# A change to a kernel

A Trainium2 kernel in raw Bass. Each change is traced through the code before it is run; then its result is given, and at the end why.

## The inputs

From the reference program:

~~~python
D_MODEL = 1024
BATCH = 1
SEQ = 256
DEPTH = 2
CHUNK = 64
Q_BLOCK = 128
N_A_LAYERS = DEPTH // 2
N_B_LAYERS = DEPTH - N_A_LAYERS
SSM_GROUP = 16
SSM_GROUPS = D_MODEL // SSM_GROUP
SSM_STATE = 64
DT_MIN = 0.001
DT_MAX = 0.1
N_HEADS = 16
QK_NOPE_DIM = 64
QK_ROPE_DIM = 32
V_HEAD_DIM = 64
Q_LORA_RANK = 256
KV_LORA_RANK = 256
ROPE_THETA = 10000.0
ATTN_SCALE = 1.0 / math.sqrt(QK_NOPE_DIM + QK_ROPE_DIM)
D_FF = ((8 * D_MODEL + 3 * 256 - 1) // (3 * 256)) * 256
EPS = 1e-6
HEAD_DIM = 64
MEM_LEN = 256
MEM_HEADS = 4
MEM_W = MEM_HEADS * HEAD_DIM
MIX_W = D_MODEL
BR_W = MIX_W - MEM_W
A_HEADS = BR_W // HEAD_DIM
B_HEADS = BR_W // (2 * HEAD_DIM)
LORA_W = 64
LORA_A = 64
N_A = DEPTH // 2
N_B = DEPTH - N_A
A_SHIFT = 3 * BR_W + LORA_W + LORA_A
A_IN = A_SHIFT + BR_W + 2 * MEM_W
B_IN = 2 * BR_W + 2 * MEM_W
NORM_EPS = 1e-6
LNX_EPS = 64e-5
_drawn_inputs = setup_inputs
def setup_inputs(seed=0):
    out = dict(first_inputs(seed))
    for name, value in second_inputs(seed + 1).items():
        if name != "x":
            out[name + "_2"] = value
    return out
def setup_inputs(seed=0):
    import zlib
    import numpy as np
    out = dict(_drawn_inputs(seed))
    spreads = {}
    factors = {'norm1_g': 7.839,
     'norm2_g': 2.709,
     's5_lam_re': 200.0,
     's5_b_glu': 8.0,
     'kv_ada_b': 3.423,
     'kv_norm_g': 8.0,
     'kv_a_norm_g': 8.0,
     'k_nope_norm_g': 8.0,
     'k_rope_norm_g': 8.0,
     'mla_q_norm_g': 8.0,
     'mla_q_nope_norm_g': 8.0,
     'mla_q_rope_norm_g': 8.0,
     'mem_norm_2': 8.0,
     'a_lnx_b_2': 22.008,
     'b_lam_k1_2': 25.53,
     'post_norm_2': 2.799,
     'a_w2_2': 8.0,
     'a_a0_2': 8.0,
     'a_a2_2': 3.308,
     'a_k_k_2': 8.0,
     'a_k_a_2': 8.0,
     'a_r_k_2': 2.908,
     'a_lnx_w_2': 8.0,
     'kv_norm_2': 8.0,
     'b_lam_q2_2': 2.921,
     'b_lam_k2_2': 32.109,
     'b_subln_2': 22.161}
    for name, (base, spread) in spreads.items():
        noise = np.random.default_rng([zlib.crc32(name.encode()), seed]).standard_normal(out[name].shape)
        drawn = base * np.exp(spread * noise) if base else spread * noise
        out[name] = __import__('jax').numpy.asarray(drawn.astype(out[name].dtype))
    for name, factor in factors.items():
        out[name] = (out[name] * factor).astype(out[name].dtype)
    return out
~~~

## The kernel

This version passes the check below. Parts that the changes do not touch are left out, as marked.

~~~python
from contextlib import ExitStack
import math
import numpy as np
import concourse.bass as bass
from concourse import mybir
F32 = mybir.dt.float32
I32 = mybir.dt.int32
ALU = mybir.AluOpType
ACT = mybir.ActivationFunctionType
AX_X = mybir.AxisListType.X
P = 128
T = 256
D = 1024
KC = D // P
FF = 2816
# ... lines 16 to 21 left out
BJ = 8
# ... lines 23 to 30 left out
MW = 256
# ... lines 32 to 36 left out
HB = 6
# ... lines 38 to 44 left out
RING = 4
PANEL = 2048
ARING = 2
EARLY = 20
WIDE = 20
HALF = 1024
ARENA = 30168
# ... lines 52 to 73 left out
    half = (p[:, None] // 64) == (p[None, :] // 64)
# ... lines 75 to 102 left out
        hi, lo = t[None, :], row[:, None]
# ... lines 104 to 108 left out
    bias = np.zeros((P, HB, 2, T), np.float32)
# ... lines 110 to 114 left out
    at, cols = {}, 0
    for n, a in parts.items():
        at[n] = (cols, a.shape[1])
        cols += a.shape[1]
    return at, np.concatenate([np.asarray(a, np.float32) for a in parts.values()], axis=1)
CONST_AT, CONSTANTS = shape_constants()
# ... lines 121 to 134 left out
    at, counts = {}, []
# ... lines 136 to 142 left out
def blocks_kernel(nc, a, constants, out):
    ctx = ExitStack()
    with ctx:
# ... lines 146 to 152 left out
        gains = sb("gains", 8 * KC)
# ... lines 154 to 158 left out
        aring = sb("aring", ARING * PANEL)
        acc = sb("acc", PANEL)
        arena = sb("arena", ARENA)
# ... lines 162 to 165 left out
        def done(name):
            if name not in sems:
                sems[name] = ctx.enter_context(nc.semaphore(name))
            return sems[name]
        filled = [done(f"bank{b}_filled") for b in range(8)]
        emptied = [done(f"bank{b}_emptied") for b in range(8)]
        panel_landed = [done(f"panel{i}_landed") for i in range(2 * RING)]
# ... lines 173 to 183 left out
            def step(self):
                self.n += 1
                self.last = (done(self.name), self.n)
                return done(self.name), 1
            def signals(self, name):
                made[name] = made.get(name, 0) + 1
                self.last = (done(name), made[name])
                return done(name), 1
            def empties(self, key):
                b, n = use[key]
                self.last = (emptied[b], n)
                return emptied[b], 1
        def next_bank(key, pool="a"):
            b = POOLS[pool][turns[pool] % len(POOLS[pool])]
            turns[pool] += 1
            n = bank_uses[b]
            bank_uses[b] += 1
            use[key] = (b, n + 1)
            return emptied[b], n
        def fills(key):
            return filled[use[key][0]], 1
        def filled_at(key):
            b, n = use[key]
            return filled[b], n
        def emptied_at(key):
            b, n = use[key]
            return emptied[b], n
        def bank_of(key):
            return psum[:, use[key][0], :]
        def chunk_bank(key):
            return bank_of(key)[:, 0:NBR * CR].rearrange("p (i t) -> p i t", t=CR)
        def carve(base, n):
            return arena[:, base:base + n]
# ... lines 217 to 219 left out
        ident, ones, half = con("ident"), con("ones"), con("half")
        VEC_AT, VEC_N = vector_rows()
# ... lines 222 to 225 left out
        def cols(name, j, k):
            i, r, _ = VEC_AT[name]
            return vec[:, i * P + r + j:i * P + r + j + k]
        def ada_cols(layer, which):
            if layer == "kv":
                return ada[:, 96 + which * 8:96 + which * 8 + 8]
            return ada[:, layer * 48 + which * 8:layer * 48 + which * 8 + 8]
        ADA_BLOCKS = [(0, 0, PANEL), (0, PANEL, PANEL), (0, 2 * PANEL, HALF), (0, 2 * PANEL + HALF, HALF),
                      (1, 0, PANEL), ("kv", 0, PANEL), (1, PANEL, PANEL), (1, 2 * PANEL, PANEL)]
        ADA_PANELS = [(blk, ks) for blk, (_, _, n) in enumerate(ADA_BLOCKS)
# ... lines 236 to 238 left out
        xT3 = xT[:, :].rearrange("p (k t) -> p k t", t=T)
        hT3 = hT[:, :].rearrange("p (k t) -> p k t", t=T)
# ... lines 241 to 299 left out
        def ada_slot(i):
            if i < WIDE:
                return ADA_SLOTS[i], ADA_SLOTS[:i + 1].count(ADA_SLOTS[i])
            slot = i % ARING
            earlier = ADA_SLOTS.count(slot)
            return slot, earlier + (i - WIDE) // ARING + 1
        def ada_here(i):
            slot, turn_ = ada_slot(i)
# ... lines 308 to 318 left out
        def ada_taken(i):
            blk, ks = ADA_PANELS[i]
# ... lines 321 to 325 left out
        class Carver:
            def __init__(self, base=0):
                self.o = base
            def __call__(self, n):
                self.o += n
                assert self.o <= ARENA, self.o
                return carve(self.o - n, n)
        NGU = FF // P
        NDN = NGU // 2
        hid = carve(ARENA - FF // P * T, FF // P * T).rearrange("p (n t) -> p n t", t=T)
        m1 = Carver(2 * (2 * T + 2 * MW))
        h2 = m1(KC * T).rearrange("p (k t) -> p k t", t=T)
        raw_h = carve(m1.o - KC * T, KC * (T + 1)).rearrange("p (k t) -> p k t", t=T + 1)
        raw_a = aring[:, 0:KC * T].rearrange("p (k t) -> p k t", t=T)
        pair_sum = stat[:, :].rearrange("p (m t) -> p m t", t=T)[:, 0:4:3, :]
        square_sum = stat[:, 0:T]
        root_cols, rstd_cols = stat[:, T:T + 2], stat[:, T + 4:T + 6]
# ... lines 343 to 348 stand in the diff
        k_tok1, q_tok1 = [m1(2 * H1 * DQK).rearrange("p (b h n) -> p b h n", b=2, n=DQK) for _ in range(2)]
        v1 = m1(2 * D).rearrange("p (b n) -> p b n", n=D)
        HEADS_AT = m1.o
        qh = m1(H1 * T).rearrange("p (h t) -> p h t", t=T)
        kh = m1(H1 * T).rearrange("p (h t) -> p h t", t=T)
# ... lines 354 to 359 stand in the diff
        pos_f = m1(2)
        turned = m1(2 * H1 * DR).rearrange("p (m h n) -> p m h n", m=2, n=DR)
# ... lines 362 to 437 left out
        PLAN, at = [], 0
# ... lines 439 to 463 left out
        HEAD_LAG = 2
# ... lines 465 to 467 left out
        weights = []
        def in_columns(name, w, n_cols, order=None):
            rows_ = w.rearrange("(k p) n -> p k n", p=P)
# ... lines 471 to 477 stand in the diff
                if j < NDN:
                    for w in (wg, wu):
# ... lines 480 to 486 left out
        for ks in (slice(0, KVA_SPLIT), slice(KVA_SPLIT, KC)):
# ... lines 488 to 509 left out
        places += [carve(HEADS_AT + i * PANEL, PANEL) for i in range(RING)]
        order = list(range(2 * RING))
# ... lines 512 to 518 stand in the diff
            place.append(p)
            turn.append(len(uses[p]) + 1)
            before.append(uses[p][-1] if uses[p] else None)
            uses[p].append(i)
# ... lines 523 to 528 stand in the diff
        for blk, ks in ADA_PANELS:
            layer, at, n = ADA_BLOCKS[blk]
            ada_source.append(ada_w[layer][:, ks[0]:ks[-1] + 1, at:at + n])
        block = ctx.enter_context(nc.Block())
        @block.tensor
        def _(eng):
            pe = Program("tensor")
            def mm(dst, w, x, first=True, last=True):
                return eng.matmul(dst, w, x, start=first, stop=last)
            def panel():
                i = taken[0]
                taken[0] += 1
                return slot(i), (panel_landed[place[i]], 16 * turn[i])
# ... lines 542 to 798 left out
            def mean_of_sum(key, pool="a"):
                eng.wait_ge(*next_bank(key, pool))
                eng.wait_ge(done("square_sums"), SUMS.index(key) + 1)
                mm(bank_of(key)[:, 0:T], ones, square_sum).then_inc(*fills(key))
            def mean_columns(key, direct=(), pool="a"):
                eng.wait_ge(*next_bank(key, pool))
                ps = bank_of(key)
                for x, (sig, n, src) in enumerate((*direct, ("square_sums", SUMS.index(key) + 1, square_sum))):
                    eng.wait_ge(done(sig), n)
                    for b in range(2):
                        last = eng.matmul(ps[:, b:b + 1], src[:, b * P:(b + 1) * P], ones[:, 0:1],
                                          start=x == 0 and b == 0, stop=x == len(direct), skip_group_check=True)
                last.then_inc(*fills(key))
            def spread_rstd(key):
                eng.wait_ge(done("rstd_columns"), COLUMN_NORMS.index(key) + 1)
                ps = bank_of(key)
                for b in range(2):
                    last = mm(ps[:, T + b * P:T + (b + 1) * P], rstd_cols[:, b:b + 1].to_broadcast([P, P]), ident)
                last.then_inc(*pe.signals("rstd_spread"))
            def project(name, x, n_cols, chunks=KC, ready=None, pool="a", order=None):
                order = order or range((n_cols + 255) // 256)
                for i in order:
                    m = min(256, n_cols - 256 * i)
                    w, landed = panel()
                    eng.wait_ge(*landed)
# ... lines 824 to 826 left out
                    for j in range(m // P):
                        for k in range(chunks):
                            if ready and i == order[0] and j == 0:
# ... lines 830 to 835 stand in the diff
                def down(j):
                    w, landed = panel()
                    eng.wait_ge(*landed)
                    for kk in range(2):
# ... lines 840 to 843 left out
                        for c in range(KC):
# ... lines 845 to 847 left out
                            if j == NDN - 1 and kk == 1 and c % 2:
                                last.then_inc(*fills(("dn", l, c // 2)))
                    if j < NDN - 1:
                        last.then_inc(*pe.signals("down_used"))
                for j in range(NDN):
                    g, landed = panel()
                    eng.wait_ge(*landed)
# ... lines 855 to 885 stand in the diff
                    if j:
                        down(j - 1)
                down(NDN - 1)
            def attend(at, steps):
# ... lines 890 to 903 left out
                def values(p):
# ... lines 905 to 908 left out
                    for kb in range(2):
                        for r in range(2):
                            last = eng.matmul(ps[r * HD:(r + 1) * HD, 0:P], at.value(p, r, kb),
                                              at.turned[:, p % 2, r, kb * P:(kb + 1) * P], start=kb == 0, stop=kb == 1,
                                              skip_group_check=True)
# ... lines 914 to 936 left out
            def memory_kv(l):
                project(("k_mem", l), memn[l], MW, ready=("memn_ready", KC * l), pool="b")
                w, landed = panel()
# ... lines 940 to 1007 left out
            vw, landed = panel()
            eng.wait_ge(*landed)
            def v_mem_part(i):
                b, ks = i // 4, range(2 * (i % 4), 2 * (i % 4) + 2)
# ... lines 1012 to 1035 left out
            for t in range(H1 + HEAD_LAG + 1):
# ... lines 1037 to 1049 left out
                if t > HEAD_LAG + 1 and t % 2 == 0:
                    pair = (t - HEAD_LAG - 2) // 2
                    for h in (2 * pair, 2 * pair + 1):
                        eng.wait_ge(*emptied_at(("pt1", h)))
                    eng.wait_ge(*next_bank(("o1", pair), "b"))
                    ps = bank_of(("o1", pair))
                    for b, lo, keys in ((0, 0, slice(0, T)), (1, P, slice(T, 3 * P))):
                        for r in range(2):
                            h = 2 * pair + r
                            last = eng.matmul(ps[r * DV:(r + 1) * DV, lo:T], v1[:, b, h * DV:(h + 1) * DV],
                                              head_t[:, h % 4, keys], start=b == 0, stop=b == 1, skip_group_check=True)
# ... lines 1061 to 1067 stand in the diff
            ps = bank_of(("a_in", A_ORDER[0])).rearrange("p (m t) -> p m t", t=T)
            for j in range(2):
                for k in range(KC):
                    if j == 0:
                        eng.wait_ge(done(f"raw_ready{k % 2}"), KC + k // 2 + 1)
# ... lines 1073 to 1126 left out
            BESIDE = {1: ("k_tok", k7, con7("eye64")), 2: ("v_tok", v7, con7("centre"))}
# ... lines 1128 to 1428 left out
            for i in range(4):
                w, landed = panel()
# ... lines 1431 to 1448 left out
        def _(sp):
# ... lines 1450 to 1479 left out
            for m, x in enumerate(groups):
                sp.dma_start(group_rows[:, m, :], x.rearrange("(g q) -> g q", q=P5)).then_inc(done("groups_landed"), 16)
            load_vectors((1, 2))
# ... lines 1483 to 1489 stand in the diff
                if place[i] >= RING:
                    key = weights[i][2]
                    sp.wait_ge(*filled_at(("gt", 3) if key[1] == 0 else ("s1", H1 - 1)))
                sp.dma_start(slot(i), weights[i][0]).then_inc(panel_landed[place[i]], 16)
            for i in range(2):
                sp.wait_ge(*emptied_at(("kernT", i)))
# ... lines 1496 to 1513 left out
        def _(eng):
            v = Program("vector")
            V = nc.vector
            def tt(dst, x, y, op):
                return V.tensor_tensor(dst, x, y, op)
            def ts(dst, x, s1, s2, op0, op1=ALU.bypass):
                return V.tensor_scalar(dst, x, s1, s2, op0, op1)
            def stt(dst, x, s, y, op0, op1):
                return V.scalar_tensor_tensor(dst, x, s, y, op0, op1)
            ada_next = [EARLY]
            def ada_panel():
                i = ada_next[0]
                ada_next[0] += 1
                blk, ks = ADA_PANELS[i]
                n = ADA_BLOCKS[blk][2]
                slot, turn_ = ada_slot(i)
# ... lines 1530 to 1560 left out
            def sum_squares(sig, base, pairs, src=sq3, last=3):
                for pair in pairs:
                    eng.wait_ge(done(sig), base + pair + 1)
                    if pair == 1:
                        tt(pair_sum, src[:, 0:2, :], src[:, 2:4, :], ALU.add).then_inc(*v.step())
                    else:
                        eng.wait_ge(*v.last)
                        tt(pair_sum, pair_sum, src[:, 2 * pair:2 * pair + 2, :], ALU.add).then_inc(*v.step())
                if pairs[-1] == last:
                    eng.wait_ge(*v.last)
                    tt(square_sum, pair_sum[:, 0, :], pair_sum[:, 1, :], ALU.add).then_inc(*v.signals("square_sums"))
# ... lines 1572 to 1768 left out
            V.tensor_copy(raw_h[:, :, T], ada_cols(0, 3)).then_inc(*v.signals("raw_shift"))
# ... lines 1770 to 1789 left out
                return bank_of(key)[:, T:2 * T]
            def scale_chunks(dst, gain, sig, chunks=KC, src=xT3, by=rstd):
# ... lines 1792 to 1814 stand in the diff
                    eng.wait_ge(*filled_at(("dn", l, c // 2)))
# ... lines 1816 to 1825 stand in the diff
                        eng.wait_ge(*emptied_at(("s", at.name, p, r)))
                    V.reciprocal(soft2[:, 2, 2 * p:2 * p + 2], soft2[:, 1, 2 * p:2 * p + 2]).then_inc(*v.step())
# ... lines 1828 to 1848 left out
            V.tensor_copy(rstd, inverse_columns(("ms", 1))).then_inc(*v.empties(("ms", 1)))
# ... lines 1850 to 1865 left out
            V.tensor_copy(pos_f, pos_i.bitcast(I32)).then_inc(*v.empties(("ms", 2)))
# ... lines 1867 to 1970 left out
            for t in range(H1 + HEAD_LAG + 1):
# ... lines 1972 to 1985 left out
                if t > HEAD_LAG and (t - HEAD_LAG - 1) % 2:
                    pair = (t - HEAD_LAG - 1) // 2
# ... lines 1988 to 1990 left out
            V.tensor_copy(raw_h[:, :, T], ada_cols(1, 3)).then_inc(*v.signals("raw_shift"))
            for c in range(KC):
# ... lines 1993 to 1996 left out
                if c % 2:
                    eng.wait_ge(*v.last)
                    ts(raw_h[:, c, 0:T], xT3[:, c, :], g[:, c:c + 1], None, ALU.mult).then_inc(*v.signals("raw_ready1"))
                if c in (5, 7):
                    sum_squares("squares", 8, (c // 2 - 1,))
# ... lines 2002 to 2009 stand in the diff
            ts(keep_k, cols("a_k_a_2", 0, 6), -1.0, 1.0, ALU.mult, ALU.add).then_inc(*v.step())
            inverse_root(("ms", 4))
# ... lines 2012 to 2278 left out
        def _(eng):
            s = Program("scalar")
            def act(dst, x, f, **k):
                return eng.activation(dst, x, f, **k)
# ... lines 2283 to 2411 left out
            for i in range(4):
# ... lines 2413 to 2418 left out
                for k in (2 * i, 2 * i + 1):
                    eng.wait_ge(done("x_ready"), k + 1)
                    act(raw_h[:, k, 0:T], xT3[:, k, :], ACT.Identity, scale=gains[:, k:k + 1])\
# ... lines 2422 to 2434 stand in the diff
                    if r == 3:
                        act(raw_a[:, 2 * pair, :], xT3[:, 2 * pair, :], ACT.Identity,
                            scale=cols("pre_norm_2", 0, KC)[:, 2 * pair:2 * pair + 1]).then_inc(*s.signals("raw_ready0"))
                    act(sq[:, pair * 2 * T:(pair + 1) * 2 * T], xT[:, pair * 2 * T:(pair + 1) * 2 * T], ACT.Square)\
                        .then_inc(*s.signals("squares"))
# ... lines 2440 to 2447 left out
            def shift(dst, layer, which, base):
                for k in range(KC):
# ... lines 2450 to 2455 stand in the diff
                    .then_inc(*s.signals("silu_ready"))
                extra(0)
                for c in range(1, NGU):
                    eng.wait_ge(*filled_at(("gu", l, c)))
                    ps = bank_of(("gu", l, c))
                    act(hid[:, c, :], ps[:, 0:T], ACT.Silu).then_inc(*s.signals("silu_ready"))
                    extra(c)
# ... lines 2463 to 2500 left out
            for pair in range(4):
                two = slice(2 * pair, 2 * pair + 2)
# ... lines 2503 to 2575 left out
            for t in range(H1 + HEAD_LAG):
                if t < H1:
                    if t >= 4:
                        eng.wait_ge(*filled_at(("pt1", t - 4)))
                    for u, lo, hi in ((2 * t, 0, P), (2 * t + 1, P, 3 * P)):
                        eng.wait_ge(done("max_mla"), 2 * t + 2)
                        act(head_p[:, t % 4, lo:hi], bank_of(("s1", t))[:, lo:hi], ACT.Exp, bias=soft[:, 0, u:u + 1],
                            accum_out=soft[:, 1, u:u + 1]).then_inc(*(s.empties(("s1", t)) if lo else s.step()))
                if t >= HEAD_LAG:
                    h = t - HEAD_LAG
                    eng.wait_ge(*filled_at(("pt1", h)))
                    if h >= 4:
                        eng.wait_ge(*filled_at(("o1", h // 2 - 2)))
                    act(head_t[:, h % 4, :], bank_of(("pt1", h))[:, 0:3 * P], ACT.Copy).then_inc(*s.empties(("pt1", h)))
# ... lines 2590 to 2597 stand in the diff
                for i in panels:
                    key, pos = ("a_in", i), A_ORDER.index(i)
                    eng.wait_ge(*(filled_at(key) if pos else emptied_at(key)))
# ... lines 2601 to 2856 left out
~~~

## The check

Each version is built for the chip and then run in the instruction-level simulator with its race detector on. The run must end, and the outputs must be finite and agree with the reference within bounds. A version can fail by a data race, a semaphore race, a deadlock, NaN or inf, wrong values, a read of memory that it has not written, or a refusal by the build. The simulator fills memory that was never written with NaN and refuses most reads of bytes that still belong to an earlier tile.

## Change 1, to the kernel above

~~~diff
--- before.py
+++ after.py
@@ -343,6 +343,11 @@
         SUMS = [("ms", 1), ("ms", 2), "ms_mem", ("ms", 3), ("ms", 4), ("ms_out", 0), ("ms", 5)]
         COLUMN_NORMS = [("ms", 1), ("ms", 2), ("ms_out", 0)]
         a9 = stat[:, 0:2 * T].rearrange("p (m t) -> p m t", t=T)
+        halves = Carver(m1.o + KC)
+        sums = halves(4 * 3 * HALF // 2)
+        h_sums = halves(KC * T).rearrange("p (x k t) -> p x k t", x=4, t=P)
+        first_sum, third_sum = [[halves(T).rearrange("p (m t) -> p m t", t=P) for _ in range(2)] for _ in range(2)]
+        up_rows = [halves(2 * T).rearrange("p (m t) -> p m t", t=T) for _ in range(2)]
         latent = [m1(2 * T).rearrange("p (k t) -> p k t", t=T) for _ in range(2)]
         latent_tok = [m1(2 * RKV).rearrange("p (b n) -> p b n", n=RKV) for _ in range(2)]
         krope_tok = m1(2 * DR).rearrange("p (b n) -> p b n", n=DR)
@@ -354,6 +359,8 @@
         k_sq = kh[:, :, :].rearrange("p h t -> p (h t)")[:, 0:2 * H1 * DN].rearrange("p (b h n) -> p b h n", b=2, n=DN)
         q_sq = qh[:, :, :].rearrange("p h t -> p (h t)")[:, 0:2 * H1 * DQK].rearrange("p (b h n) -> p b h n", b=2, n=DQK)
         o1 = m1(KC * T).rearrange("p (k t) -> p k t", t=T)
+        hid_sums = [acc[:, 0:12 * P], carve(m1.o - KC * T, 12 * P), aring[:, KC * T:KC * T + 9 * P]]
+        hid_sums = [x.rearrange("p (x j t) -> p x j t", x=3, t=P) for x in hid_sums]
         gain_rows = m1(2 * DQK).rearrange("p (m n) -> p m n", n=DQK)
         angle = m1(4 * DR).rearrange("p (m b n) -> p m b n", b=2, n=DR // 2)
         pos_i = m1(2)
@@ -471,7 +478,28 @@
             for i in order or range((n_cols + 255) // 256):
                 m = min(256, n_cols - 256 * i)
                 weights.append((rows_[:, :, 256 * i:256 * i + m], (rows_.shape[1], m), (*name, i)))
+        HALVED = (1,)
+        DOWN_PANELS = 3
+        UNITS = NDN - 1 + DOWN_PANELS * KC // 2
+        gate_up_at, down_at = {}, {}
+        def down_pairs(q):
+            return range(4 * q, min(4 * q + 4, NDN))
+        def swiglu_halves(l):
+            wg, wu = [a[x][l].rearrange("(k p) n -> p k n", p=P) for x in ("ffn_w_gate", "ffn_w_up")]
+            wd = a["ffn_w_down"][l].rearrange("(k p) n -> p k n", p=P)
+            for j in range(NDN):
+                gate_up_at[l, j] = len(weights)
+                for w in (wg, wu):
+                    weights.append((w[:, :, j * 256:(j + 1) * 256], (KC, 256), ("p7", l, j) if j else ("gu", l, 1)))
+            for i in range(KC // 2):
+                for q in range(DOWN_PANELS):
+                    ks = [2 * x for x in down_pairs(q)]
+                    down_at[l, DOWN_PANELS * i + q] = len(weights)
+                    weights.append((wd[:, ks[0]:ks[-1] + 2, i * 256:(i + 1) * 256], (2 * len(ks), 256),
+                                    ("half", l, DOWN_PANELS * i + q)))
         def swiglu_weights(l):
+            if l in HALVED:
+                return swiglu_halves(l)
             wg, wu = [a[x][l].rearrange("(k p) n -> p k n", p=P) for x in ("ffn_w_gate", "ffn_w_up")]
             wd = a["ffn_w_down"][l].rearrange("(j k p) n -> j p k n", k=2, p=P)
             for j in range(NDN + 1):
@@ -512,7 +540,7 @@
         uses = [[] for _ in places]
         place, turn, before = [], [], []
         for i, (_, _, key) in enumerate(weights):
-            wide = key[0] in ("gu", "down", "dn")
+            wide = key[0] in ("gu", "down", "dn", "p7", "half")
             p = next(p for p in order if wide or p < RING)
             order.remove(p)
             order.append(p)
@@ -523,6 +551,30 @@
         def slot(i):
             shape = weights[i][1]
             return places[place[i]][:, 0:shape[0] * shape[1]].rearrange("p (k n) -> p k n", n=shape[1])
+        def landed_at(i):
+            return panel_landed[place[i]], 16 * turn[i]
+        def silu_base(l):
+            return sum(NDN + 1 if x in HALVED else NGU for x in range(l))
+        def copy_of(l, j):
+            return (NDN - 1 + KC // 2) * HALVED.index(l) + j
+        def nth_of(l, j):
+            return (NDN - 1) * HALVED.index(l) + j - 1
+        def unit_of(l, j):
+            return UNITS * HALVED.index(l) + j - 1
+        def down_unit(l, d):
+            return UNITS * HALVED.index(l) + NDN - 1 + d
+        def panels_used(l, d):
+            n, (i, q) = DOWN_PANELS - 1, divmod(d, DOWN_PANELS)
+            return n * (KC // 2 * HALVED.index(l) + i) + q + 1
+        def unit_sums(j):
+            return sums[:, (j - 1) % 2 * 3 * HALF:((j - 1) % 2 + 1) * 3 * HALF].rearrange("p (x k n) -> p x k n", x=3, n=256)
+        def down_sums(d):
+            n = 3 * HALF // 2
+            return sums[:, d % 4 * n:(d % 4 + 1) * n].rearrange("p (x k n) -> p x k n", x=3, n=P)
+        def hid_pair(js):
+            return hid[:, 2 * js[0]:2 * js[-1] + 2, :].rearrange("p (j r) t -> p j r t", r=2)
+        def hid_sum(x, js):
+            return hid_sums[js[0] // 4][:, x, js[0] % 4:js[-1] % 4 + 1, :]
         ada_w = {l: a["ada_w"][l].rearrange("(k p) n -> p k n", p=P) for l in range(2)}
         ada_w["kv"] = a["kv_ada_w"].rearrange("(k p) n -> p k n", p=P)
         ada_source = []
@@ -830,6 +882,107 @@
                                 eng.wait_ge(done(ready[0]), ready[1] + k + 1)
                             last = mm(ps[:, j, :], w[:, k, j * P:(j + 1) * P], x[:, k, :], k == 0, k == chunks - 1)
                     last.then_inc(*fills(key))
+            def first_chunks(l, h_base, g, u):
+                eng.wait_ge(done("raw_shift"), l + 1)
+                for key, w in ((("gate0", l), g), (("gu", l, 0), u)):
+                    eng.wait_ge(*next_bank(key))
+                    ps = bank_of(key)
+                    for k in range(KC):
+                        if w is g:
+                            eng.wait_ge(done(f"raw_ready{k % 2}"), KC // 2 * l + k // 2 + 1)
+                        last = mm(ps[:, 0:T + 1], w[:, k, 0:P], raw_h[:, k, :], k == 0, k == KC - 1)
+                        if w is u and l == 0 and k == 1:
+                            mean_columns(("ms", 1))
+                        if w is u and l == 0 and k == 3:
+                            spread_rstd(("ms", 1))
+                    last.then_inc(*fills(key))
+                    if w is g and l:
+                        mean_of_sum(("ms", 3))
+                eng.wait_ge(*next_bank(("gu", l, 1)))
+                ps = bank_of(("gu", l, 1)).rearrange("p (m t) -> p m t", t=T)
+                for i, w in enumerate((g, u)):
+                    for k in range(KC):
+                        if i == 0:
+                            eng.wait_ge(done("h_ready"), h_base + k + 1)
+                        last = mm(ps[:, i, :], w[:, k, P:2 * P], hT3[:, k, :], k == 0, k == KC - 1)
+                last.then_inc(*fills(("gu", l, 1)))
+            def swiglu_of_halves(l, h_base):
+                g, landed = panel()
+                eng.wait_ge(*landed)
+                u, landed = panel()
+                eng.wait_ge(*landed)
+                first_chunks(l, h_base, g, u)
+                def multiply(key, w, x, first=True):
+                    ps = bank_of(key)
+                    for m in range(2):
+                        for k in range(KC // 2):
+                            last = eng.matmul(ps[:, m * P:(m + 1) * P], w[:, k, m * P:(m + 1) * P], x[:, k, :],
+                                              start=first and m == 0 and k == 0, stop=k == KC // 2 - 1,
+                                              skip_group_check=True)
+                    return last
+                lo, hi = slice(0, KC // 2), slice(KC // 2, KC)
+                t1, t2, t3, t4 = [h_sums[:, x] for x in range(4)]
+                for j in range(1, NDN):
+                    g, landed = panel()
+                    eng.wait_ge(*landed)
+                    u, landed = panel()
+                    eng.wait_ge(*landed)
+                    n, nth, pool = unit_of(l, j), nth_of(l, j), "ab"[j % 2]
+                    s1, s2, s4 = [unit_sums(j)[:, x] for x in range(3)]
+                    p1, p6, p7, p5 = [(x, l, j) for x in ("p1", "p6", "p7", "p5")]
+                    eng.wait_ge(*next_bank(p1, pool))
+                    multiply(p1, g[:, lo], hT3[:, lo, 0:P]).then_inc(*pe.signals("half_products"))
+                    eng.wait_ge(done("weights_combined"), 4 * n + 2)
+                    if j == 1:
+                        eng.wait_ge(done("tokens_combined"), 28 * HALVED.index(l) + 3)
+                    eng.wait_ge(*next_bank(p6, pool))
+                    multiply(p6, s2, t2).then_inc(*fills(p6))
+                    eng.wait_ge(done("weights_combined"), 4 * n + 3)
+                    eng.wait_ge(*next_bank(p7, pool))
+                    multiply(p7, u[:, lo], t3).then_inc(*pe.signals("half_products"))
+                    eng.wait_ge(*next_bank(p5, pool))
+                    multiply(p5, s1, t1).then_inc(*pe.signals("half_products"))
+                    eng.wait_ge(done("first_copied"), copy_of(l, j))
+                    multiply(p1, g[:, hi], hT3[:, hi, 0:P], False).then_inc(*fills(p1))
+                    eng.wait_ge(done("weights_combined"), 4 * n + 4)
+                    eng.wait_ge(done("halves_read"), 2 * nth + 2)
+                    multiply(p5, s4, hT3[:, hi, P:T], False).then_inc(*fills(p5))
+                    if j == 1:
+                        eng.wait_ge(done("tokens_combined"), 28 * HALVED.index(l) + 4)
+                    eng.wait_ge(done("halves_read"), 2 * nth + 1)
+                    multiply(p7, u[:, hi], t4, False).then_inc(*fills(p7))
+                for i in range(KC // 2):
+                    dp, dn = ("dp", l, i), ("dn", l, i)
+                    eng.wait_ge(*next_bank(dp))
+                    eng.wait_ge(*next_bank(dn, "b"))
+                    px, py = [bank_of(x).rearrange("p (x t) -> p x t", t=P) for x in (dp, dn)]
+                    for q in range(DOWN_PANELS):
+                        js = down_pairs(q)
+                        d = DOWN_PANELS * i + q
+                        w, landed = panel()
+                        eng.wait_ge(*landed)
+                        w = w.rearrange("p (j r) n -> p j r n", r=2)
+                        hp = hid_pair(js)
+                        s1, s2, s4 = [down_sums(d)[:, x] for x in range(3)]
+                        t1, t2, t4 = [hid_sum(x, js) for x in range(3)]
+                        def multiply(to, at, w, x):
+                            for jj in range(len(js)):
+                                last = eng.matmul(to[:, at, :], w[:, jj], x[:, jj], start=q == 0 and jj == 0 and at == 0,
+                                                  stop=q == DOWN_PANELS - 1 and jj == len(js) - 1, skip_group_check=True)
+                            return last
+                        if i == 0:
+                            eng.wait_ge(done("tokens_combined"), 28 * HALVED.index(l) + 4 + 8 * (q + 1))
+                        multiply(px, 0, w[:, :, 0, 0:P], hp[:, :, 0, 0:P])
+                        eng.wait_ge(done("weights_combined"), 4 * down_unit(l, d) + 4)
+                        multiply(px, 1, s2, t2)
+                        multiply(px, 2, w[:, :, 0, P:2 * P], hp[:, :, 0, P:T])
+                        last = multiply(px, 3, s1, t1)
+                        if q == DOWN_PANELS - 1:
+                            last.then_inc(*fills(dp))
+                        multiply(py, 0, w[:, :, 1, 0:P], hp[:, :, 1, 0:P])
+                        multiply(py, 1, s4, hp[:, :, 1, P:T])
+                        last = multiply(py, 2, w[:, :, 1, P:2 * P], t4)
+                        last.then_inc(*(fills(dn) if q == DOWN_PANELS - 1 else pe.signals("down_panel")))
             def swiglu(l, h_base, extra):
                 dn_free = [next_bank(("dn", l, i), "b") for i in range(4)]
                 dn = [bank_of(("dn", l, i)).rearrange("p (m t) -> p m t", t=T) for i in range(4)]
@@ -855,31 +1008,13 @@
                     u, landed = panel()
                     eng.wait_ge(*landed)
                     if j == 0:
-                        eng.wait_ge(done("raw_shift"), l + 1)
-                        for key, w in ((("gate0", l), g), (("gu", l, 0), u)):
-                            eng.wait_ge(*next_bank(key))
-                            ps = bank_of(key)
-                            for k in range(KC):
-                                if w is g:
-                                    eng.wait_ge(done(f"raw_ready{k % 2}"), KC // 2 * l + k // 2 + 1)
-                                last = mm(ps[:, 0:T + 1], w[:, k, 0:P], raw_h[:, k, :], k == 0, k == KC - 1)
-                                if w is u and l == 0 and k == 1:
-                                    mean_columns(("ms", 1))
-                                if w is u and l == 0 and k == 3:
-                                    spread_rstd(("ms", 1))
-                            last.then_inc(*fills(key))
-                            if w is g and l:
-                                mean_of_sum(("ms", 3))
-                    for m in range(2):
+                        first_chunks(l, h_base, g, u)
+                    for m in range(2) if j else ():
                         c = 2 * j + m
-                        if c == 0:
-                            continue
                         eng.wait_ge(*next_bank(("gu", l, c)))
                         ps = bank_of(("gu", l, c)).rearrange("p (m t) -> p m t", t=T)
                         for i, w in enumerate((g, u)):
                             for k in range(KC):
-                                if c == 1 and i == 0:
-                                    eng.wait_ge(done("h_ready"), h_base + k + 1)
                                 last = mm(ps[:, i, :], w[:, k, m * P:(m + 1) * P], hT3[:, k, :], k == 0, k == KC - 1)
                         last.then_inc(*fills(("gu", l, c)))
                     extra(j)
@@ -1061,7 +1196,7 @@
                     last.then_inc(*fills(("o1", pair)))
             eng.wait_ge(*emptied_at(("o1", H1 // 2 - 1)))
             project("wo1", o1, D)
-            swiglu(1, 3 * KC, lambda j: None)
+            swiglu_of_halves(1, 3 * KC)
             w, landed = panel()
             eng.wait_ge(*landed)
             eng.wait_ge(*next_bank(("a_in", A_ORDER[0])))
@@ -1483,7 +1618,13 @@
             def load(i):
                 if before[i] is not None:
                     key = weights[before[i]][2]
-                    if key[0] == "down":
+                    if key[0] == "half":
+                        pair, q = divmod(key[2], DOWN_PANELS)
+                        if q == DOWN_PANELS - 1:
+                            sp.wait_ge(*filled_at(("dn", key[1], pair)))
+                        else:
+                            sp.wait_ge(done("down_panel"), panels_used(*key[1:]))
+                    elif key[0] == "down":
                         sp.wait_ge(done("down_used"), (NDN - 1) * key[1] + key[2] + 1)
                     else:
                         sp.wait_ge(*filled_at(key))
@@ -1792,23 +1933,174 @@
                 for k in range(chunks):
                     stt(dst[:, k, :], src[:, k, :], gain[:, k:k + 1], by, ALU.mult, ALU.mult)\
                         .then_inc(*v.signals(sig))
-            def swiglu(l, extra):
+            def combine_tokens(l, h_base):
+                eng.wait_ge(done("h_ready"), h_base + KC)
+                b11, b12, b21, b22 = [hT3[:, k:k + KC // 2, t:t + P] for k in (0, KC // 2) for t in (0, P)]
+                t1, t2, t3, t4 = [h_sums[:, x] for x in range(4)]
+                tt(t1, b12, b11, ALU.subtract).then_inc(*v.signals("tokens_combined"))
+                one = v.last
+                tt(t3, b22, b12, ALU.subtract).then_inc(*v.signals("tokens_combined"))
+                eng.wait_ge(*one)
+                tt(t2, b22, t1, ALU.subtract).then_inc(*v.signals("tokens_combined"))
+                eng.wait_ge(*v.last)
+                tt(t4, b21, t2, ALU.subtract).then_inc(*v.signals("tokens_combined"))
+            def combine_weights(l, j, part):
+                lo, hi = slice(0, KC // 2), slice(KC // 2, KC)
+                at, n = gate_up_at[l, j], unit_of(l, j)
+                g, u = slot(at), slot(at + 1)
+                s1, s2, s4 = [unit_sums(j)[:, x] for x in range(3)]
+                if part == 1:
+                    eng.wait_ge(*landed_at(at + 1))
+                    tt(s1, u[:, lo], u[:, hi], ALU.add).then_inc(*v.signals("weights_combined"))
+                elif part == 2:
+                    eng.wait_ge(*landed_at(at))
+                    eng.wait_ge(done("weights_combined"), 4 * n + 1)
+                    tt(s2, s1, g[:, lo], ALU.subtract).then_inc(*v.signals("weights_combined"))
+                elif part == 3:
+                    tt(u[:, lo], g[:, lo], u[:, lo], ALU.subtract).then_inc(*v.signals("weights_combined"))
+                else:
+                    eng.wait_ge(done("weights_combined"), 4 * n + 2)
+                    tt(s4, g[:, hi], s2, ALU.subtract).then_inc(*v.signals("weights_combined"))
+            def combine_down(l, d):
+                n = len(down_pairs(d % DOWN_PANELS))
+                w = slot(down_at[l, d]).rearrange("p (j r) n -> p j r n", r=2)
+                a11, a12, a21, a22 = [w[:, :, r, m:m + P] for m in (0, P) for r in range(2)]
+                s1, s2, s4 = [down_sums(d)[:, x, 0:n] for x in range(3)]
+                eng.wait_ge(*landed_at(down_at[l, d]))
+                if d >= 4:
+                    i, q = divmod(d - 4, DOWN_PANELS)
+                    if q < DOWN_PANELS - 1:
+                        eng.wait_ge(done("down_panel"), panels_used(l, d - 4))
+                    else:
+                        eng.wait_ge(*filled_at(("dn", l, i)))
+                tt(s1, a21, a22, ALU.add).then_inc(*v.signals("weights_combined"))
+                one = v.last
+                tt(a21, a11, a21, ALU.subtract).then_inc(*v.signals("weights_combined"))
+                eng.wait_ge(*one)
+                tt(s2, s1, a11, ALU.subtract).then_inc(*v.signals("weights_combined"))
+                eng.wait_ge(*v.last)
+                tt(s4, a12, s2, ALU.subtract).then_inc(*v.signals("weights_combined"))
+            hid_done = [None]
+            def combine_hidden(js):
+                h = hid_pair(js)
+                b11, b12, b21, b22 = [h[:, :, r, t:t + P] for r in range(2) for t in (0, P)]
+                t1, t2, t4 = [hid_sum(x, js) for x in range(3)]
+                eng.wait_ge(*hid_done[0])
+                tt(t1, b12, b11, ALU.subtract).then_inc(*v.signals("tokens_combined"))
+                one = v.last
+                tt(b12, b22, b12, ALU.subtract).then_inc(*v.signals("tokens_combined"))
+                eng.wait_ge(*one)
+                tt(t2, b22, t1, ALU.subtract).then_inc(*v.signals("tokens_combined"))
+                eng.wait_ge(*v.last)
+                tt(t4, b21, t2, ALU.subtract).then_inc(*v.signals("tokens_combined"))
+            def first_chunks(l, between):
                 columns = gains[:, 7 * KC:7 * KC + 2]
                 eng.wait_ge(*filled_at(("gate0", l)))
                 V.tensor_copy(columns[:, 0:1], bank_of(("gate0", l))[:, T:T + 1]).then_inc(*v.step())
                 tt(hid[:, 0, :], bank_of(("gate0", l))[:, 0:T], rstd, ALU.mult).then_inc(*v.empties(("gate0", l)))
+                between(0)
                 eng.wait_ge(*filled_at(("gu", l, 0)))
                 V.tensor_copy(columns[:, 1:2], bank_of(("gu", l, 0))[:, T:T + 1]).then_inc(*v.step())
                 tt(stat[:, 0:T], bank_of(("gu", l, 0))[:, 0:T], rstd, ALU.mult).then_inc(*v.step())
                 eng.wait_ge(*v.last)
-                eng.wait_ge(done("silu_ready"), l * NGU + 1)
+                eng.wait_ge(done("silu_ready"), silu_base(l) + 1)
                 stt(hid[:, 0, :], stat[:, 0:T], columns[:, 1:2], hid[:, 0, :], ALU.add, ALU.mult)\
                     .then_inc(*v.empties(("gu", l, 0)))
-                extra(0)
-                for c in range(1, NGU):
+                between(1)
+                eng.wait_ge(*filled_at(("gu", l, 1)))
+                eng.wait_ge(done("silu_ready"), silu_base(l) + 2)
+                tt(hid[:, 1, :], hid[:, 1, :], bank_of(("gu", l, 1))[:, T:2 * T], ALU.mult)\
+                    .then_inc(*v.empties(("gu", l, 1)))
+            def swiglu_of_halves(l, h_base, behind):
+                def between(c):
+                    if c == 0:
+                        combine_weights(l, 1, 1)
+                        combine_weights(l, 1, 2)
+                    else:
+                        combine_tokens(l, h_base)
+                        combine_weights(l, 1, 3)
+                        combine_weights(l, 1, 4)
+                        combine_weights(l, 2, 1)
+                first_chunks(l, between)
+                half_0, half_1 = slice(0, P), slice(P, T)
+                for j in range(1, NDN):
+                    nth, two = nth_of(l, j), slice(2 * j, 2 * j + 2)
+                    p1, p6, p7, p5 = [(x, l, j) for x in ("p1", "p6", "p7", "p5")]
+                    u2, u3, up = first_sum[j % 2], third_sum[j % 2], up_rows[j % 2]
+                    def ps(key):
+                        return bank_of(key)[:, 0:T].rearrange("p (m t) -> p m t", t=P)
+                    if j < NDN - 1:
+                        combine_weights(l, j + 1, 2)
+                    eng.wait_ge(done("first_copied"), copy_of(l, j))
+                    eng.wait_ge(*filled_at(p6))
+                    tt(u2, ps(p6), u2, ALU.add).then_inc(*v.empties(p6))
+                    two_ready = v.last
+                    if j < NDN - 1:
+                        combine_weights(l, j + 1, 3)
+                    else:
+                        combine_down(l, 0)
+                    eng.wait_ge(*two_ready)
+                    eng.wait_ge(done("half_products"), 3 * nth + 2)
+                    tt(u3, ps(p7), u2, ALU.add).then_inc(*v.signals("halves_read"))
+                    eng.wait_ge(*v.last)
+                    eng.wait_ge(done("half_products"), 3 * nth + 3)
+                    tt(up[:, :, half_1], ps(p5), u3, ALU.add).then_inc(*v.signals("halves_read"))
+                    if j < NDN - 1:
+                        combine_weights(l, j + 1, 4)
+                    else:
+                        combine_down(l, 1)
+                    if j % 2 == 0:
+                        combine_hidden([j - 2, j - 1])
+                    eng.wait_ge(*filled_at(p5))
+                    tt(hid[:, two, half_1], ps(p5), u2, ALU.add).then_inc(*v.empties(p5))
+                    if j < NDN - 2:
+                        combine_weights(l, j + 2, 1)
+                    eng.wait_ge(*filled_at(p7))
+                    tt(up[:, :, half_0], ps(p7), u3, ALU.add).then_inc(*v.empties(p7))
+                    eng.wait_ge(*v.last)
+                    eng.wait_ge(*emptied_at(p1))
+                    eng.wait_ge(done("silu_ready"), silu_base(l) + 2 + j)
+                    tt(hid[:, two, :], hid[:, two, :], up, ALU.mult).then_inc(*v.step())
+                    hid_done[0] = v.last
+                combine_hidden([NDN - 1])
+                def down_outputs(i):
+                    dp, dn = ("dp", l, i), ("dn", l, i)
+                    px, py = [bank_of(x).rearrange("p (x t) -> p x t", t=P) for x in (dp, dn)]
+                    u2, u3 = first_sum[i % 2], third_sum[i % 2]
+                    out0, out1 = up_rows[i % 2][:, 0, :], up_rows[i % 2][:, 1, :]
+                    eng.wait_ge(done("first_copied"), copy_of(l, NDN + i))
+                    tt(u2[:, 1], px[:, 1], u2[:, 0], ALU.add).then_inc(*v.step())
+                    eng.wait_ge(*v.last)
+                    tt(u3[:, 0], px[:, 2], u2[:, 1], ALU.add).then_inc(*v.step())
+                    three = v.last
+                    tt(u3[:, 1], px[:, 3], u2[:, 1], ALU.add).then_inc(*v.step())
+                    eng.wait_ge(*three)
+                    tt(out1[:, half_1], px[:, 3], u3[:, 0], ALU.add).then_inc(*v.empties(dp))
+                    eng.wait_ge(*filled_at(dn))
+                    tt(out1[:, half_0], py[:, 2], u3[:, 0], ALU.add).then_inc(*v.step())
+                    tt(out0[:, half_0], py[:, 0], u2[:, 0], ALU.add).then_inc(*v.step())
+                    tt(out0[:, half_1], py[:, 1], u3[:, 1], ALU.add).then_inc(*v.empties(dn))
+                    for c, x in ((2 * i, out0), (2 * i + 1, out1)):
+                        eng.wait_ge(*v.last)
+                        stt(xT3[:, c, :], x, ada_cols(l, 5)[:, c:c + 1], xT3[:, c, :], ALU.mult, ALU.add)\
+                            .then_inc(*v.signals("down_added"))
+                    eng.wait_ge(*v.last)
+                    behind(i)
+                combine_down(l, 2)
+                combine_down(l, 3)
+                ahead = 4
+                for i in range(KC // 2):
+                    for d in range(ahead, min(3 * i + 6, DOWN_PANELS * KC // 2)):
+                        combine_down(l, d)
+                    ahead = 3 * i + 6
+                    down_outputs(i)
+            def swiglu(l, extra):
+                first_chunks(l, lambda c: extra(0) if c else None)
+                extra(1)
+                for c in range(2, NGU):
                     eng.wait_ge(*filled_at(("gu", l, c)))
                     ps = bank_of(("gu", l, c))
-                    eng.wait_ge(done("silu_ready"), l * NGU + c + 1)
+                    eng.wait_ge(done("silu_ready"), silu_base(l) + c + 1)
                     tt(hid[:, c, :], hid[:, c, :], ps[:, T:2 * T], ALU.mult).then_inc(*v.empties(("gu", l, c)))
                     extra(c)
                 for c in range(KC):
@@ -1816,10 +2108,6 @@
                     ps = bank_of(("dn", l, c // 2)).rearrange("p (m t) -> p m t", t=T)
                     stt(xT3[:, c, :], ps[:, c % 2, :], ada_cols(l, 5)[:, c:c + 1], xT3[:, c, :], ALU.mult, ALU.add)\
                         .then_inc(*(v.empties(("dn", l, c // 2)) if c % 2 else v.step()))
-                    if l and c % 2:
-                        eng.wait_ge(*v.last)
-                        ts(raw_a[:, c, :], xT3[:, c, :], cols("pre_norm_2", 0, KC)[:, c:c + 1], None, ALU.mult)\
-                            .then_inc(*v.signals("raw_ready1"))
             def attend(at, steps):
                 def normalize(p):
                     for r in range(2):
@@ -2002,8 +2290,14 @@
             sum_squares("squares", 8, (3,))
             inverse_root(("ms", 3))
             scale_chunks(hT3, g, "h_scaled")
-            swiglu(1, lambda c: None)
-            sum_squares("squares", 12, (1, 2, 3))
+            def begin_recurrent(i):
+                c = 2 * i + 1
+                ts(raw_a[:, c, :], xT3[:, c, :], cols("pre_norm_2", 0, KC)[:, c:c + 1], None, ALU.mult)\
+                    .then_inc(*v.signals("raw_ready1"))
+                if i > 1:
+                    sum_squares("squares", 12, (i - 1,))
+            swiglu_of_halves(1, 3 * KC, begin_recurrent)
+            sum_squares("squares", 12, (3,))
             keep = columns2[:, 0:19]
             ts(keep, cols("a_shift_mu_2", 0, 19), -1.0, 1.0, ALU.mult, ALU.add).then_inc(*v.step())
             keep_k = columns2[:, 19:25]
@@ -2422,13 +2716,17 @@
                         .then_inc(*s.signals(f"raw_ready{k % 2}"))
                 act(sq[:, i * 2 * T:(i + 1) * 2 * T], xT[:, i * 2 * T:(i + 1) * 2 * T], ACT.Square)\
                     .then_inc(*s.signals("squares"))
-            def squares(r):
+            def squares(r, ahead=lambda pair: None):
                 for pair in range(4):
+                    ahead(pair)
                     if r >= len(UPDATES):
                         eng.wait_ge(done("post_added"), KC * (r - len(UPDATES)) + 2 * (pair + 1))
                     else:
                         key = UPDATES[r]
-                        eng.wait_ge(*emptied_at((*key, pair)))
+                        if key[0] == "dn" and key[1] in HALVED:
+                            eng.wait_ge(done("down_added"), KC * HALVED.index(key[1]) + 2 * pair + 2)
+                        else:
+                            eng.wait_ge(*emptied_at((*key, pair)))
                     if r == 2:
                         act(raw_h[:, 2 * pair, 0:T], xT3[:, 2 * pair, :], ACT.Identity,
                             scale=gains[:, 2 * pair:2 * pair + 1]).then_inc(*s.signals("raw_ready0"))
@@ -2450,6 +2748,26 @@
                     eng.wait_ge(done("h_scaled"), base + k + 1)
                     act(dst[:, k, :], dst[:, k, :], ACT.Identity, bias=ada_cols(layer, which)[:, k:k + 1])\
                         .then_inc(*s.signals("h_ready"))
+            def swiglu_of_halves(l):
+                eng.wait_ge(*emptied_at(("gate0", l)))
+                act(hid[:, 0, :], hid[:, 0, :], ACT.Silu, bias=gains[:, 7 * KC:7 * KC + 1])\
+                    .then_inc(*s.signals("silu_ready"))
+                eng.wait_ge(*filled_at(("gu", l, 1)))
+                act(hid[:, 1, :], bank_of(("gu", l, 1))[:, 0:T], ACT.Silu).then_inc(*s.signals("silu_ready"))
+                for j in range(1, NDN):
+                    nth, two = nth_of(l, j), slice(2 * j, 2 * j + 2)
+                    p1, p5 = ("p1", l, j), ("p5", l, j)
+                    ps = bank_of(p1)[:, 0:T].rearrange("p (m t) -> p m t", t=P)
+                    eng.wait_ge(done("half_products"), 3 * nth + 1)
+                    act(first_sum[j % 2], ps, ACT.Copy).then_inc(*s.signals("first_copied"))
+                    eng.wait_ge(*filled_at(p1))
+                    act(hid[:, two, 0:P], ps, ACT.Silu).then_inc(*s.empties(p1))
+                    eng.wait_ge(*emptied_at(p5))
+                    act(hid[:, two, P:T], hid[:, two, P:T], ACT.Silu).then_inc(*s.signals("silu_ready"))
+            def copy_down(l, i):
+                key = ("dp", l, i)
+                eng.wait_ge(*filled_at(key))
+                act(first_sum[i % 2][:, 0, :], bank_of(key)[:, 0:P], ACT.Copy).then_inc(*s.signals("first_copied"))
             def swiglu(l, extra=lambda c: None):
                 eng.wait_ge(*emptied_at(("gate0", l)))
                 act(hid[:, 0, :], hid[:, 0, :], ACT.Silu, bias=gains[:, 7 * KC:7 * KC + 1])\
@@ -2590,8 +2908,8 @@
             squares(2)
             root(("ms", 3))
             shift(hT3, 1, 3, 3 * KC)
-            swiglu(1)
-            squares(3)
+            swiglu_of_halves(1)
+            squares(3, lambda pair: copy_down(1, pair))
             root(("ms", 4))
             eng.wait_ge(done("shift_clear"), 1)
             def shift_panels(panels):
~~~

### Trace

1. The hunks, in order.
- Arena carving: adds `sums`, `h_sums`, `first_sum`, `third_sum`, `up_rows` and `hid_sums` (in `acc`, the `o1` span and `aring`).
- Weight list: for layer 1, 22 gate/up panels keyed `p7` (the first two keyed `gu`), then 12 down panels keyed `half`.
- Panel placement: `wide` gains `p7` and `half`.
- Index helpers: `landed_at`, `silu_base`, `copy_of`, `nth_of`, `unit_of`, `down_unit`, `panels_used` and the views.
- Tensor: `first_chunks` and `swiglu_of_halves`, with banks p1, p6, p7, p5 from alternating pools and `dp`/`dn`; semaphores `half_products`, `down_panel`.
- Tensor: `swiglu` now calls `first_chunks`, and layer 1 calls the new routine.
- Sync: `load` waits on `dn` or `down_panel` for `half` panels.
- Vector: combines (`weights_combined`, `tokens_combined`, `halves_read`), products, down outputs (`down_added`) and `begin_recurrent`.
- Scalar: `squares` gets `ahead`; new `swiglu_of_halves` and `copy_down` signal `first_copied`.

2. Space. From the printed carves, `m1.o` starts at 2*(512+512)+2048 = 4096. `halves` begins at 4104 and takes 6144+2048+1024+1024 = 10240, so it ends at 14344. If nothing left out intervenes, `HEADS_AT` is 4096+1024+1024+64+6144+2048 = 14400. The four wide panel places end at 22592, where `o1` begins. `hid_sums[1]` covers 22592 to 24128, and `hid` begins at 30168-5632 = 24536. The new regions are disjoint.

3. Does `weights_combined` count in the order that the waits assume? The vector calls run (1,1),(1,2),(1,3),(1,4),(2,1), then at j=1 (2,2),(2,3),(2,4),(3,1). At j=8 they end with (10,1), and at j=9 with (10,4). At j=10 `combine_down(l, 0)` and `combine_down(l, 1)` follow. `down_unit(1,0)` = 10, so the PE wait for d=0 is 44, which is its fourth increment. This closes.

4. Could `sums` be overwritten too early? The (j+2,1) write at trip j shares a buffer with unit j and comes after `eng.wait_ge(*filled_at(p5))`. The last uses of s1 and s4 are p5's two multiplies, and s2's use in p6 is issued before them. Matmuls complete in program order, as the Trainium skill's TensorE page states. `down_sums(0)` and `down_sums(1)` occupy elements 0 to 3071, unit 9's buffer, and its p5 is already done. d=2 and d=3 take the upper half after p5 of unit 10. From d=4, `down_panel` or `dn` guards the reuse. Closed.

5. Panel reloads. A `p7` panel is released by `filled_at(("p7", l, j))`, signalled by `multiply(p7, u[:, hi], t4, False)`, which is the unit's last PE use. The vector reads of g and u precede `weights_combined` 4n+4, on which PE waits before that. `panels_used` for d=0,1,3,4 gives 1,2,3,4, matching the increments when q<2. Closed.

6. Token counts. `combine_tokens` gives 4. Hidden pairs [0,1],[2,3] bring the total to 12, and the wait at q=0 is 4+8 = 12. The waits at q=1 and q=2 are 20 and 28, the last one including `[NDN - 1]`. Closed.

7. PSUM bits in a split product. For p7, the first call has `start=True` only at m=0, k=0, which clears the bank's bits. The m=1 columns then overwrite on clear bits and accumulate. The second call passes `first=False`, so every matmul there has `start=False` and the bits are still set. By the Trainium skill's PSUM page, such a matmul adds. The vector read between them is ordered by `halves_read` 2*nth+1. At j=1, nth=0: the vector waits for `half_products` 2, reads, increments to 1, and PE waits for 1. The read of p5 gives 2, on which PE waits before its second p5 call. No bank is read and written at once here.

8. Scalar and vector order. The copy of p1 into `first_sum[j % 2]` waits for `half_products` 3*nth+1. PE resumes p1 only after `first_copied`, and `copy_of(1,1)` = 1 agrees. At j=3 the scalar rewrites `first_sum[1]` after it waited `emptied_at(p5)` of j=1, the last vector read of `u2`. Before SiLU of the second token half it waits on the same event. For down, `copy_of(1, 11)` = 11 follows the ten unit copies. Closed.

9. The arithmetic. With A11=g lo, A12=g hi, A21=u lo, A22=u hi and B as `hT3` blocks, the combines give
 s1 = A21+A22, s2 = s1-A11, u lo becomes A11-A21, s4 = A12-s2,
 t1 = B12-B11, t2 = B22-t1, t3 = B22-B12, t4 = B21-t2.
Call the products P1=A11B11, P2=A12B21, P3=s4B22, Q4=A22t4, P5=s1t1, P6=s2t2, P7=(A11-A21)t3. The four outputs should be:
 gate, first tokens = P1+P2;
 gate, second tokens = P1+P6+P5+P3;
 up, first tokens = P1+P6+P7+Q4;
 up, second tokens = P1+P6+P7+P5.

10. What does the code form? `tt(u2, ps(p6), u2, ALU.add)` gives u2 = P1+P6. `tt(u3, ps(p7), u2, ALU.add)` reads the bank when it holds P7, so u3 = P1+P6+P7. `up[:, :, half_1]` = P5+u3 is right. After the second p5 call the bank holds P5+P3, and `ps(p5)` + u2 is right for the gate. P1 accumulates P2, which is also right.

11. The first tokens of up: is the addend consistent with the bank? By step 7 the bank of p7 now holds P7+Q4, not Q4 alone. The line is `tt(up[:, :, half_0], ps(p7), u3, ALU.add)`, giving P7+Q4+P1+P6+P7. That exceeds the required sum by P7. The p5 line beside it, also reading an accumulated bank, adds `u2`.

12. Could something cancel the extra P7? Check P1+P6+P7+Q4 by expansion. Write D = B22-B12. Then t2 = D+B11 and P6 = (A21+A22-A11)(D+B11). P1+P6 = (A21+A22)B11+(A21+A22-A11)D. Adding P7=(A11-A21)D gives (A21+A22)B11+A22D. Adding Q4 = A22(B21-D-B11) leaves A21B11+A22B21, exactly the up product. One P7 is needed, and two are present. Nothing rewrites u3 or zeroes the bank between; t3 differs from zero wherever the second half of B differs between its blocks.

13. Does the down product share this? There `px[:, 2]` = P7 and `py[:, 2]` = Q4 lie in separate columns. `out1[:, half_0]` = Q4+u3 with u3 = P7+P6+P1 is correct, as are the other three outputs. So the fault is confined to tokens 0..127 of up, chunks 2..21.

14. Remaining places. `begin_recurrent(i)` runs after `down_added` is awaited through `v.last`, and scalar `squares(3)` waits for 2*pair+2 of it. `copy_down(l, pair)` comes before that wait, so `down_outputs` is never starved. In `dn`, `start` is true only for column block 0 at q=0, so the other blocks overwrite on clear bits. No cycle is seen. The definitions of `POOLS`, the last use of `acc`, and the `aring` traffic are left out.

15. Weighing. The printed synchronisation, layout and counts close. The doubled P7 occurs on every schedule, for 20 of 22 hidden chunks and half of the tokens. It is finite and of the order of the products themselves, and it passes through `down_added` into the residual stream. The forecast is a run that ends with finite but wrong outputs.

Verdict before the run: it gives wrong values (chance of passing: 4 in 100).

### Result

The version failed with a data race.

~~~text
RaceCondition: Single-core race (core 0)
READ(arena) without proper synchronization with prior op WRITE(arena) which is DVE instruction #702, but this READ is only synchronized with DVE instructions through #701.
Prior Instruction I-7705 : DVE TensorTensor out=[dt.float32@arena_set+12936:[[30168, 128], [1, 128]]] in=[dt.float32@psum_set+384:[[4096, 128], [1, 128]], dt.float32@arena_set+12424:[[30168, 128], [1, 128]]] op=AluOpType.add  update:S[vector_step]++1
Current Instruction I-7711 : DVE TensorTensor out=[dt.float32@arena_set+13448:[[30168, 128], [1, 128]]] in=[dt.float32@psum_set+3712:[[4096, 128], [1, 128]], dt.float32@arena_set+12936:[[30168, 128], [1, 128]]] op=AluOpType.add  update:S[bank7_emptied]++1
~~~

## Trying a fix

The message names one missing wait in `down_outputs`. Vector instruction #702 (I-7705) adds PSUM columns 384..511, `px[:, 3]`, to `u2[:, 1]` and writes `u3[:, 1]` at arena 12936. I-7711 adds `py[:, 1]` and reads 12936 to form `out0[:, half_1]`. The change saves `three` after writing `u3[:, 0]`, so `eng.wait_ge(*three)` reaches only #701. `filled_at(dn)` concerns the banks, and no later vector wait precedes I-7711. A repair must wait for `u3[:, 1]`; taking `v.last` after both writes covers both halves with one wait. The other printed combines wait for their vector inputs. Separately, step 11's value fault stands: the bank of `p7` already holds P7+Q4, so `up[:, :, half_0]` must add `u2`, not `u3`.

~~~diff
--- before.py
+++ after.py
@@ -2057,5 +2057,5 @@
                         combine_weights(l, j + 2, 1)
                     eng.wait_ge(*filled_at(p7))
-                    tt(up[:, :, half_0], ps(p7), u3, ALU.add).then_inc(*v.empties(p7))
+                    tt(up[:, :, half_0], ps(p7), u2, ALU.add).then_inc(*v.empties(p7))
                     eng.wait_ge(*v.last)
                     eng.wait_ge(*emptied_at(p1))
@@ -2073,7 +2073,6 @@
                     eng.wait_ge(*v.last)
                     tt(u3[:, 0], px[:, 2], u2[:, 1], ALU.add).then_inc(*v.step())
-                    three = v.last
                     tt(u3[:, 1], px[:, 3], u2[:, 1], ALU.add).then_inc(*v.step())
-                    eng.wait_ge(*three)
+                    eng.wait_ge(*v.last)
                     tt(out1[:, half_1], px[:, 3], u3[:, 0], ALU.add).then_inc(*v.empties(dp))
                     eng.wait_ge(*filled_at(dn))
~~~

The wait now counts #702, and no semaphore total changes. The later read of `u2` is safe: before rewriting that buffer, the scalar engine awaits the next unit's `emptied_at(p5)`, or `dp`, which follows `tokens_combined` 28 and so `hid_done`. Both the unit and down sums then match the required products. The remaining risk is a fault in left-out code after the down projection, or rounding of the combined products against the bounds. Chance of passing: 77 in 100.

The patched version passed the check.

The pass (simulator only, not run on a chip) confirms the two hunks together; neither was run alone, so the need for `u2` rests on the products recounted in steps 10 to 12. The patch cures the race for the check with a real wait. The wait reaches one write further than one reader needs: `out1[:, half_1]`, which needs only `u3[:, 0]`, now also waits for `u3[:, 1]`. No other place to mend shows in the printed lines.

## Why change 1 failed

The rule that decides the race comes from the message: for the check, program order on VectorE does not order a write before a later read of the same bytes; a wait must count that write or something ordered after it, or an explicit drain must stand between them. Before the change, layer 1's down output had no such intermediate: each `stt` read its bank behind `filled_at(("dn", l, c // 2))`.

The rule for the values: a bank that accumulates still holds its first product, so an addend that includes that product counts it twice.

For the racing pair a chip is likely unharmed (not run). The Trainium skill's VectorE page reports the stale read between two consecutive ops and says one intervening DVE op removes it; three additions stand between these. That is a measurement, not a guarantee.

On a chip. Only the checker objects to this; by the code and the pages no harm to the result on a chip follows (not run).

The trace in hindsight. Step 15 went wrong where it claimed that the printed synchronisation closes. Step 13 is right in its arithmetic, but it visited `down_outputs` only for that. No step matched each read there with a wait. Listing the writes against `eng.wait_ge(*v.last)`, `eng.wait_ge(*three)` and the final additions would have shown one slice uncovered.

Steps 10 to 12 found a second fault, and their recount holds; the patched version adds `u2` there. That fault is apart from the race, of which alone the paragraph on the chip speaks: the doubled product comes out under every order of the accesses. No run shows that fault alone, since the race was reported first. Step 15 also forecast a run that ends with wrong outputs, which is false: the race detector, which judges the order of accesses, stopped the run before any output was compared.

To carry over. In a chain of VectorE operations, match every read of an earlier operation's result, slice by slice, with a wait on that producer's own count or on one ordered after it, or with an explicit drain between them, even when the arithmetic has already been checked. A count saved under a name does not cover a producer issued after it was saved.
